# A change to a kernel

A Trainium2 kernel in raw Bass. Each change is traced through the code before it is run; then its result is given, and at the end why.

## The inputs

From the reference program:

~~~python
D_MODEL = 1024
BATCH = 1
SEQ = 1024
DEPTH = 1
DEC_BATCH = 8
DEC_SEQ = 8
PAST_LEN = 8192
PAGE_SIZE = 128
D_MIX = D_MODEL
RG_WIDTH = D_MIX // 2
RG_HEADS = 8
RG_HEAD_DIM = RG_WIDTH // RG_HEADS
CONV_WIDTH = 4
RG_C = 8.0
GLA_WIDTH = D_MIX - RG_WIDTH
GLA_HEADS = 4
GLA_DV = GLA_WIDTH // GLA_HEADS
GLA_DK = GLA_DV // 2
GLA_KEY_WIDTH = GLA_HEADS * GLA_DK
GLA_GATE_RANK = 16
GLA_GATE_NORMALIZER = 16.0
GLA_CHUNK = 32
D_FF = 2816
N_MEM = 256
XA_HEADS = 4
XA_HEAD_DIM = D_MODEL // XA_HEADS
EPS = 1e-6
OFF_RG_X = 0
OFF_RG_Y = OFF_RG_X + RG_WIDTH
OFF_Q = OFF_RG_Y + RG_WIDTH
OFF_K = OFF_Q + GLA_KEY_WIDTH
OFF_V = OFF_K + GLA_KEY_WIDTH
OFF_G = OFF_V + GLA_WIDTH
OFF_A = OFF_G + GLA_WIDTH
D_IN = OFF_A + GLA_GATE_RANK
kernel_name = "hymba_rglru_gla_macaron_memxattn_step"
~~~

The reference program's inputs, by name, type and shape:

~~~text
x_prompt: float32 [1, 1024, 1024]
x_sample: float32 [8, 8, 1024]
cache_mem_k: float32 [8, 256, 4, 256]
cache_mem_v: float32 [8, 256, 4, 256]
state_conv: float32 [8, 3, 512]
state_rglru: float32 [8, 512]
state_gla: float32 [8, 4, 64, 128]
mem_prompt: float32 [1, 256, 1024]
ffn1_norm: float32 [1024]
ffn1_w_gate: float32 [1024, 2816]
ffn1_w_up: float32 [1024, 2816]
ffn1_w_down: float32 [2816, 1024]
mix_norm: float32 [1024]
w_in: float32 [1024, 2576]
conv_w: float32 [4, 512]
conv_b: float32 [512]
rg_w_a: float32 [8, 64, 64]
rg_b_a: float32 [8, 64]
rg_w_x: float32 [8, 64, 64]
rg_b_x: float32 [8, 64]
rg_lambda: float32 [512]
rg_out_norm: float32 [512]
gla_w_a2: float32 [16, 256]
gla_b_a2: float32 [256]
gla_out_norm: float32 [128]
w_out: float32 [1024, 1024]
xattn_norm: float32 [1024]
mem_norm: float32 [1024]
w_cq: float32 [1024, 1024]
w_ck: float32 [1024, 1024]
w_cv: float32 [1024, 1024]
w_co: float32 [1024, 1024]
ffn2_norm: float32 [1024]
ffn2_w_gate: float32 [1024, 2816]
ffn2_w_up: float32 [1024, 2816]
ffn2_w_down: float32 [2816, 1024]
final_norm: float32 [1024]
~~~

## The kernel

This version passes the check below. Parts that the changes do not touch are left out, as marked.

~~~python
from contextlib import ExitStack
import concourse.bass as bass
from concourse import mybir
P = 128
D = 1024
KT = D // P
FF = 2816
FT = FF // P
SEQ, NSEQ, TS = 1024, 8, 8
SAMPLE = NSEQ * TS
TOK = SEQ + SAMPLE
MEM = 256
HEADS = 4
RANK = 16
# ... lines 15 to 17 left out
NS = [384, 384, 320]
NMAX = 384
# ... lines 20 to 35 left out
ITS = FT // 2
FFN_TILES = 6 * ITS
STAGE_TILES = {"rg": (0, 8), "gla": (8, 12), "out": (20, 8), "memk": (28, 8), "memv": (36, 8), "cq": (44, 8), "co": (52, 8)}
STAGES = [("rg", 0), ("gla", 0), ("rg", 1), ("out", 0), ("gla", 1), ("rg", 2), ("out", 1), ("gla", 2),
          ("memk", 0), ("memv", 0), ("out", 2), ("cq", 0), ("co", 0), ("cq", 1), ("co", 1), ("cq", 2), ("co", 2)]
FIRST = {}
_t = 0
for _s in STAGES:
    FIRST[_s] = _t
# ... lines 45 to 50 stand in the diff
    def __init__(self, kind, n, groups, rows, N, outs):
        self.kind, self.n, self.groups, self.rows, self.N, self.outs = kind, n, groups, rows, N, outs
        self.T = (N + P - 1) // P
NORMS = {}
AFTER_XA = [("xan", 1), ("xan", 2), ("ffn2", 0)]
def _norm(kind, n):
# ... lines 57 to 67 left out
    before = list(NORMS.values())
# ... lines 69 to 77 left out
TURN = {}
# ... lines 79 to 162 left out
def program(nc, a, out):
# ... lines 164 to 166 left out
    with ctx:
        def at(name, shape, offset, dtype=F32):
            offset = (offset + 31) // 32 * 32
            size = 4
            for s in shape[1:]:
                size *= s
            assert offset + size <= end, (name, offset + size - end)
            return nc.alloc_sbuf_tensor_at(name, shape, dtype, offset=offset), offset + size
        x, o = at("x", [P, KT, TOK], base)
        sq, o = at("sq", [P, 4, NMAX], o)
        cst, o = at("cst", [P, NC_A], o)
        vec, o = at("vec", [P, NV], o)
# ... lines 179 to 189 stand in the diff
            a_hi[n], o = at(f"a_hi{n}", [P, KT, NS[n]], o, F32R)
            a_lo[n], o = at(f"a_lo{n}", [P, KT, NS[n]], o, F32R)
        h_hi, h_lo = [None] * 2, [None] * 2
        frow, _ = at("frow", [P, 4, TOK], o)
# ... lines 194 to 197 left out
        sq_b, _ = at("sq_b", [P, 4, NMAX], o - 4 * 2 * NMAX)
# ... lines 199 to 203 left out
        S, _ = at("S", [P, 8, 2, P], hole_hi)
        qm, q = at("qm", [P, 2, KT, SAMPLE], hole_hi)
        pt0, _ = at("pt0", [P, 2 * HEADS, P], q)
        cmix, q = at("cmix", [P, NCONST - NC_A], hole_lo)
        pt1, _ = at("pt1", [P, 2 * HEADS, P], q)
# ... lines 209 to 213 left out
        pr, _ = at("pr", [P, 2, HEADS, MEM], hole_raw)
        assert q <= operands
        o = operands
        xn_hi, o = at("xn_hi", [P, KT, NMAX], o, F32R)
        xn_lo, o2 = at("xn_lo", [P, KT, NMAX], o, F32R)
# ... lines 219 to 221 left out
        s0_b, _ = at("s0_b", [P, 2, 2, P], q)
        I, _ = at("I", [P, 4, NMAX], o + 4 * 4 * NMAX)
        o = o2
        mo_lo, o2 = at("mo_lo", [P, KT, NMAX], o, F32R)
        s0_a, _ = at("s0_a", [P, NSEQ - 2, 2, P], o)
        Z, q = at("Z", [P, 2, NMAX], o)
        E_, _ = at("E_", [P, 2, NMAX], q)
        T_, _ = at("T_", [P, 4, NMAX], o + 4 * 4 * NMAX)
        osb, _ = at("osb", [P, 4, NMAX], o + 4 * 4 * NMAX)
        qa, _ = at("qa", [P, KT, NMAX], o)
# ... lines 232 to 237 left out
        memx, _ = at("memx", [P, KT, MEM], o2)
# ... lines 239 to 243 left out
        w_al_hi, o = at("w_al_hi", [P, KT, RANK], o, F32R)
# ... lines 245 to 254 left out
        R, o = at("R", [P, 4, NMAX], o)
# ... lines 256 to 266 left out
        def sem(name):
            return ctx.enter_context(nc.semaphore(name))
        raw_in = [sem(f"raw_in{k}") for k in range(6)]
        x_in = [sem(f"x_in{n}") for n in range(3)]
        const_in, mix_in, mem_in, state_in, s0_in = [sem(k) for k in ("const_in", "mix_in", "mem_in", "state_in", "s0_in")]
# ... lines 272 to 277 stand in the diff
        squared, summed, sq_used = sem("squared"), sem("summed"), sem("sq_used")
        scaled, normed = sem("scaled"), sem("normed")
        bank_full = [sem(f"bank_full{b}") for b in range(8)]
        bank_free = [sem(f"bank_free{b}") for b in range(8)]
        dve_chain, act_chain = sem("dve_chain"), sem("act_chain")
        lam_done, wal_done = sem("lam_done"), sem("wal_done")
        taps_in, taps_out = sem("taps_in"), sem("taps_out")
        conv_done, mult_ready, rg_out = sem("conv_done"), sem("mult_ready"), sem("rg_out")
        decay_done, root_mult, y_done = sem("decay_done"), sem("root_mult"), sem("y_done")
        soft_done, eneg_done, edb_done, silug_done = [sem(k) for k in ("soft_done", "eneg_done", "edb_done", "silug_done")]
        b_out, db_out, qk_out = sem("b_out"), sem("db_out"), sem("qk_out")
        max_done, pr_done, ohi_done = sem("max_done"), sem("pr_done"), sem("ohi_done")
        qm_done, ss_done, sv_done = sem("qm_done"), sem("ss_done"), sem("sv_done")
# ... lines 291 to 293 left out
        def fill_wait(eng, *key):
            b, used, _ = TURN[key]
            if used:
                eng.wait_ge(bank_free[b], used)
        def full_wait(eng, *key):
            b, _, filled = TURN[key]
# ... lines 300 to 304 left out
        def read_wait(eng, *key):
            b, used, _ = TURN[key]
# ... lines 307 to 318 left out
        GATE_UP_STEPS = 6 * ITS
        DOWNS = 3 * KT * ITS
        def wait_source(eng, kind, n):
            if kind == "ffn1":
                eng.wait_ge(x_in[n], 16)
            elif kind == "mix":
                eng.wait_ge(x_added, DOWNS - 3 * KT + KT * (n + 1))
# ... lines 326 to 335 left out
            elif kind == "ffn2":
                eng.wait_ge(evicted, FIRST["co", n] + 8)
            elif kind == "fin":
                eng.wait_ge(x_added, 2 * DOWNS - 3 * KT + KT * (n + 1))
        def squares(kind, q):
            return sq_b if kind == "fin" and q else sq
        def rows_apart(kind, n):
            return kind in ("ffn1", "fin") or kind == "ffn2" and n > 0
        @block.sync
        def _(sp):
            def load_x(n):
                sp.dma_start(x[:, :, tokens(n)], a["x"].rearrange("(k p) t -> p k t", p=P)[:, :, tokens(n)]).then_inc(x_in[n], 16)
# ... lines 348 to 368 stand in the diff
                        sp.wait_ge(ss_done, i - 2)
                    elif i - 3 == NSEQ - 1:
                        full_wait(sp, "sc", 2, 2, 1)
                    else:
# ... lines 373 to 381 stand in the diff
                    sp.dma_start(cmix[:, :], a["consts"][:, NC_A:NCONST]).then_inc(mix_in, 16)
                    sp.dma_start(bd[:, :, :], a["gates"]).then_inc(mix_in, 16)
                    sp.dma_start(w_a2[:, :], a["w_a2"]).then_inc(mix_in, 16)
                    sp.dma_start(h0[:, :, :], a["h0"]).then_inc(mix_in, 16)
                    sp.dma_start(R[:, 0, 0:KT * RANK], a["w_alow"]).then_inc(mix_in, 16)
                    sp.dma_start(taps_s[:, :, :, :], a["conv0"]).then_inc(state_in, 16)
                if t == FIRST["co", 2] + 6:
# ... lines 389 to 396 stand in the diff
                    read_wait(sp, "kv", 2, 1, 3)
                    sp.dma_start(out["s_s"][:, 0:NSEQ - 2], s0_a[:, :, :, :]).then_inc(states_stored, 16)
                    sp.dma_start(out["s_s"][:, NSEQ - 2:NSEQ], s0_b[:, :, :, :]).then_inc(states_stored, 16)
                    sp.dma_start(out["s_p"], S[:, (SEQ // CH) % 8, :, :]).then_inc(states_stored, 16)
                if t == FIRST["out", 2] + 3:
                    sp.wait_ge(evicted, FIRST["memv", 0] + 8)
                    sp.dma_start(out["mem_k"], kmem[:, :, :]).then_inc(stored, 16)
                    sp.dma_start(out["mem_v"], vmem[:, :, :]).then_inc(stored, 16)
# ... lines 405 to 413 stand in the diff
                    if h == 0:
                        sp.wait_ge(normed, p.out0 + 1)
                    else:
                        read_wait(sp, "rb", "fin", n, 0)
                    sp.dma_start(out["y"].rearrange("(k p) t -> p k t", p=P)[:, 4 * h:4 * h + 4, tokens(n)], yb[:, 4 * h:4 * h + 4, tokens(n)])\
                      .then_inc(y_stored, 16)
            sp.wait_ge(y_stored, 16 * 6)
        @block.gpsimd
        def _(pool):
            def low(slot_, count):
# ... lines 424 to 434 stand in the diff
            pool.wait_ge(evicted, FIRST["rg", 2] + 4)
# ... lines 436 to 444 stand in the diff
            def link(ins):
                chain[0] += 1
                ins.then_inc(act_chain, 1)
                act.wait_ge(act_chain, chain[0])
            def prep(slot_, uses):
                act.wait_ge(raw_in[slot_], 16 * uses)
                nc.scalar.activation(w_hi_sb[:, slot_, :], raw[:, slot_, :], ACT.Copy).then_inc(w_hi, 1)
            mix_uses = MIX_TILES // RING
# ... lines 453 to 463 stand in the diff
                    if q == 0:
                        wait_source(act, kind, n)
                        before = [k for k, v in NORMS.items() if v.index == p.index - 1]
                        if before and not rows_apart(*before[0]):
                            act.wait_ge(normed, p.out0)
                    if kind == "fin":
                        act.wait_ge(sq_used, p.sq0 + q - 1)
                        act.wait_ge(hid_done, 2 * GATE_UP_STEPS)
                    elif p.sq0 + q:
                        act.wait_ge(sq_used, p.sq0 + q)
                    nc.scalar.activation(squares(kind, q)[:, :, 0:p.N], norm_source(kind, n, q), ACT.Square).then_inc(squared, 1)
            def norm_root(kind, n):
                p = NORMS[kind, n]
                act.wait_ge(sq_used, p.sq0 + p.quads)
                m = p.groups * p.T
                if p.index >= 2:
                    act.wait_ge(scaled, p.index - 1)
                ins = nc.scalar.activation(st[:, p.index % 2, 0, 0:m], bank("st", kind, n)[:, 0:m], ACT.Sqrt, bias=vec[:, V_EPS:V_EPS + 1],
                                           scale=1.0 / (P * p.rows))
                release(ins, "st", kind, n)
            def norm(kind, n):
                norm_squares(kind, n)
                norm_root(kind, n)
            def ffn(f):
                kinds = (("ffn1", "mix"), ("ffn2", "fin"))[f]
                def step(q0, s, first):
                    _, n = ffn_step(first, s)
                    act.wait_ge(gu_done, f * GATE_UP_STEPS + q0 + s + 1)
                    if f or not first or s >= 2:
                        act.wait_ge(h_done, f * GATE_UP_STEPS + q0 + s - 1)
                    N = NS[n]
                    nc.scalar.activation(sil[:, s % 2, 0:N], ps[:, 4 + 2 * (s % 2), 0:N], ACT.Silu).then_inc(silu_done, 1)
                def body(it, first, last):
                    q0 = 6 * it
                    if first:
                        if f == 0:
# ... lines 500 to 507 stand in the diff
                        norm_root(kinds[0], 1)
                    step(q0, 0, first)
# ... lines 510 to 541 stand in the diff
                    body(it, False, False)
                body(ITS - 1, False, True)
            act.wait_ge(const_in, 32)
            ffn(0)
# ... lines 546 to 557 stand in the diff
                N = NS[n]
                if j in (4, 5):
                    if j == 4:
                        act.wait_ge(wal_done, 2)
# ... lines 562 to 596 left out
            def gla_gate(n):
                N = NS[n]
                act.wait_ge(evicted, FIRST["gla", n] + 12)
# ... lines 600 to 617 left out
            def states():
                act.wait_ge(rg_out, 3)
                act.wait_ge(taps_out, 2)
                act.dma_start(memx[:, :, :], a["mem"].rearrange("(k p) t -> p k t", p=P)).then_inc(mem_in, 16)
# ... lines 622 to 624 left out
                act.dma_start(out["conv_p"], taps_p[:, :, :]).then_inc(stored, 16)
                act.dma_start(out["conv_s"], taps_s[:, :, :, :]).then_inc(stored, 16)
# ... lines 627 to 633 stand in the diff
                        rg_act(n, j)
                    if j == 4:
# ... lines 636 to 639 left out
                    if j == 8 and n < 2:
                        norm_squares("mix", n + 1, (1,))
                if n < 2:
                    norm_root("mix", n + 1)
                gla_keys(n, 0)
                if n == 2:
                    states()
# ... lines 647 to 699 stand in the diff
                act.wait_ge(max_done, i + 1)
                if i >= 2:
                    full_wait(act, "pt", (i - 2) // TT, (i - 2) % TT, 1)
                for h in range(HEADS):
                    ins = nc.scalar.activation(pr[0:w, i % 2, h, :], bank("sc", n, t, h // 2)[0:w, (h % 2) * MEM:(h % 2 + 1) * MEM], ACT.Exp,
# ... lines 705 to 714 left out
            def out_hi(n, t):
                w = P if NPROMPT[n] > t * P else SAMPLE
                if w == P:
                    for q in range(2):
                        full_wait(act, "pv", n, t, q)
                        nc.scalar.activation(mo_hi[:, 4 * q:4 * q + 4, t * P:t * P + P],
                                             bank("pv", n, t, q)[:, :].rearrange("p (a i) -> p a i", a=4), ACT.Copy).then_inc(ohi_done, 1)
                    return
                for q in range(2):
                    full_wait(act, "pv", n, t, q)
                    ins = nc.scalar.activation(pr[0:SAMPLE, (TT * n + t) % 2, 2 * q:2 * q + 2, :],
                                               bank("pv", n, t, q)[0:SAMPLE, :].rearrange("p (a i) -> p a i", a=2), ACT.Copy)
                    release(ins, "pv", n, t, q)
                full_wait(act, "ot", 2)
                nc.scalar.activation(mo_hi[:, :, t * P:t * P + w], bank("ot", 2)[:, 0:8 * w].rearrange("p (a i) -> p a i", a=8), ACT.Copy)\
# ... lines 730 to 742 stand in the diff
                softmax(n, 2)
                probs_copy(n, 1)
                out_hi(n, 0)
# ... lines 746 to 755 stand in the diff
        @block.vector
        def _(dve):
# ... lines 758 to 782 left out
            def norm_rows(kind, n, between=None):
# ... lines 784 to 787 left out
                for half in range(p.groups * p.rows // 4):
                    for r in range(4):
                        row = 4 * half + r
# ... lines 791 to 809 left out
                    src = rowbuf
# ... lines 811 to 814 left out
                    if kind == "rgo":
                        hi, lo = mo_hi[:, 0:4, 0:N], mo_lo[:, 0:4, 0:N]
                    elif kind == "glo":
                        hi, lo = mo_hi[:, 4:8, 0:N], mo_lo[:, 4:8, 0:N]
                    elif kind in ("ffn1", "ffn2"):
                        hi, lo = a_hi[n][:, rows, :], a_lo[n][:, rows, :]
                    else:
                        hi, lo = xn_hi[:, rows, 0:N], xn_lo[:, rows, 0:N]
                    link(nc.vector.tensor_copy(hi, src))
                    nc.vector.tensor_tensor(lo, src, hi.bitcast(F32), ALU.subtract).then_inc(normed, 1)
                    dve.wait_ge(normed, p.out0 + half + 1)
                    if between and half == 0:
                        between()
            def norm_wait_free(kind, n):
                if kind == "mix" and n == 0:
                    dve.wait_ge(gu_done, GATE_UP_STEPS)
                if kind == "mix" and n:
                    dve.wait_ge(tile_done, FIRST["gla", n - 1] + 12)
                if kind == "mem":
                    dve.wait_ge(tile_done, FIRST["gla", 2] + 12)
                if kind == "rgo" and n == 2:
                    dve.wait_ge(states_stored, 16 * 3)
                if kind == "xan":
                    if n == 0:
                        dve.wait_ge(tile_done, FIRST["memv", 0] + 8)
                    else:
                        dve.wait_ge(tile_done, FIRST["cq", n - 1] + 8)
                if kind == "ffn2" and n == 0:
                    dve.wait_ge(tile_done, FIRST["cq", 2] + 8)
            def norm(kind, n):
                norm_head(kind, n)
                norm_wait_free(kind, n)
                norm_rows(kind, n)
            def ffn(f):
                G, X, Q = f * GATE_UP_STEPS, f * DOWNS, 3 * KT
                kinds = (("ffn1", "mix"), ("ffn2", "fin"))[f]
                def body(it, first, last=False):
                    q0 = 6 * it
                    for s in range(6):
# ... lines 854 to 867 left out
                        dve.wait_ge(silu_done, G + q0 + s + 1)
                        if f or not first or s >= 2:
                            dve.wait_ge(hid_done, G + q0 + s - 1)
                        nc.vector.tensor_tensor(hf[:, s % 2, 0:N], sil[:, s % 2, 0:N], ps[:, b + 1, 0:N], ALU.mult).then_inc(h_done, 1)
                        if f or not first:
                            dve.wait_ge(down_done, X + Q * it - Q + KT * (n + 1))
                        dve.wait_ge(h_done, G + q0 + s + 1)
                        nc.vector.tensor_copy(h_hi[ft][:, tokens(n)], hf[:, s % 2, 0:N]).then_inc(hhi_done, 1)
                        dve.wait_ge(hhi_done, G + q0 + s + 1)
                        nc.vector.tensor_tensor(h_lo[ft][:, tokens(n)], hf[:, s % 2, 0:N], h_hi[ft][:, tokens(n)].bitcast(F32), ALU.subtract)\
                          .then_inc(hid_done, 1)
                    for n in range(3):
                        def add(m):
                            d = X + Q * it + KT * n + m
                            dve.wait_ge(down_done, d + 1)
# ... lines 883 to 897 left out
                body(0, True)
                with dve.Fori(1, ITS - 1) as it:
# ... lines 900 to 918 stand in the diff
                    if j < 4:
                        np_ = NPROMPT[n]
                        if n == 2:
                            nc.vector.tensor_copy(xs[:, j, :, 3:3 + TS], ps[:, t % RING, np_:N].rearrange("p (b t) -> p b t", t=TS))
                        ins = nc.vector.tensor_copy(xbuf[:, j, 3:3 + np_], ps[:, t % RING, 0:np_])
# ... lines 924 to 935 left out
            def evict_values(n):
                t = FIRST["gla", n]
                dve.wait_ge(tile_done, t + 4)
# ... lines 939 to 944 left out
            def rg_conv(n):
                np_, N = NPROMPT[n], NS[n]
                dve.wait_ge(evicted, FIRST["rg", n] + 4)
# ... lines 948 to 998 left out
                ins = nc.vector.tensor_copy(al[:, 0:N], bank("low", n)[0:RANK, 0:N])
# ... lines 1000 to 1022 left out
            def gla_scaled(n):
# ... lines 1024 to 1026 left out
                dve.wait_ge(evicted, FIRST["gla", n] + 8)
# ... lines 1028 to 1073 left out
            dve.wait_ge(down_done, DOWNS)
# ... lines 1075 to 1080 left out
            dve.wait_ge(wal_done, 1)
            nc.vector.tensor_tensor(w_al_lo[:, :, :], R[:, 0, 0:KT * RANK].rearrange("p (k r) -> p k r", k=KT),
                                    w_al_hi[:, :, :].bitcast(F32), ALU.subtract).then_inc(wal_done, 1)
# ... lines 1084 to 1092 left out
            link(nc.vector.tensor_scalar(rgc[:, 4, :], vec[:, V_LAM:V_LAM + 4], -1.0, 0.0, ALU.mult, ALU.max))
            link(nc.vector.tensor_tensor(rgc[:, 3, :], rgc[:, 3, :], rgc[:, 4, :], ALU.add))
            link(nc.vector.tensor_scalar(rgc[:, 5, :], rgc[:, 3, :], 8.0, None, ALU.mult))
# ... lines 1096 to 1103 stand in the diff
                    evict("gla", n, j)
                    if n < 2 and j in (5, 10):
                        norm_sum("mix", n + 1, j // 10)
# ... lines 1107 to 1113 left out
                if n < 2:
                    norm_wait_free("mix", n + 1)
# ... lines 1116 to 1118 left out
                    norm_rows("mix", n + 1, first_half_of_tile_1)
# ... lines 1120 to 1135 left out
                else:
# ... lines 1137 to 1140 left out
                    norm_wait_free("mem", 0)
# ... lines 1142 to 1154 left out
                    for j in range(5, 8):
                        evict("memk", 0, j)
                    norm_head("glo", n)
# ... lines 1158 to 1165 stand in the diff
                        ins.then_inc(evicted, 4)
                    norm_sum("xan", 0, 0)
                for j in range(8 if n < 2 else 4):
# ... lines 1169 to 1207 left out
            def sample_queries(lo, hi):
                if lo == 0:
                    dve.wait_ge(evicted, FIRST["cq", 2] + 8)
# ... lines 1211 to 1218 left out
            norm_wait_free("xan", 0)
# ... lines 1220 to 1222 left out
            for n in range(3):
                beside = AFTER_XA[n]
# ... lines 1225 to 1242 left out
                norm_wait_free(*beside)
# ... lines 1244 to 1248 left out
            dve.wait_ge(evicted, MIX_TILES)
# ... lines 1250 to 1255 left out
        def _(pe):
# ... lines 1257 to 1276 left out
            def norm_spread(kind, n):
                p = NORMS[kind, n]
                if kind == "mix" and n:
                    pe.wait_ge(evicted, FIRST["gla", n - 1] + 12)
# ... lines 1281 to 1289 left out
            def norm(kind, n):
                norm_stats(kind, n)
# ... lines 1292 to 1298 stand in the diff
                        ft, n = ffn_step(first, s)
                        if first and s == 0 and f == 0:
                            norm("ffn1", 0)
                        if first and s in (0, 2):
                            norm_stats(kinds[0], n + 1, (0,))
                        if first and ft == 0:
                            pe.wait_ge(normed, NORMS[kinds[0], n].out0 + 1)
                        if n == 0:
                            pe.wait_ge(w_lo, T0 + 6 * it + 2 * ft + 2)
                        if f or not first or s >= 2:
                            pe.wait_ge(h_done, G + 6 * it + s - 1)
                        for u in range(2):
                            w = 2 * ft + u
                            for k in range(KT):
                                if first and ft == 0 and u == 0 and k == 4:
                                    pe.wait_ge(normed, NORMS[kinds[0], n].out0 + 2)
                                c = slice(k * P, k * P + P)
                                ins = split_mm(ps[:, 4 + 2 * (s % 2) + u, 0:NS[n]], w_hi_sb[:, w, c], w_lo_sb[:, w, c],
                                               a_hi[n][:, k, :], a_lo[n][:, k, :], k == 0, k == KT - 1)
                            if u:
                                ins.then_inc(gu_done, 1)
                            if first and s in (0, 2) and u == 0:
                                norm_stats(kinds[0], n + 1, (1,))
                            if first and s in (0, 2) and u:
                                norm_spread(kinds[0], n + 1)
                    pe.wait_ge(w_lo, T0 + 6 * it + 6)
                    for n in range(3):
                        pe.wait_ge(hid_done, G + 6 * it + (2 * n + 2 if first else 3 + n + 1))
                        for m in range(KT):
                            if last and n == 1 and m == 4:
                                pe.wait_ge(h_done, G + GATE_UP_STEPS)
                                norm_stats(kinds[1], 0, (0,))
                            if last and n == 2 and m == 4:
                                norm_spread(kinds[1], 0)
                            if f or not first or KT * n + m >= 4:
                                pe.wait_ge(x_added, X + Q * it + KT * n + m - 3)
                            c = slice(m * P, m * P + P)
                            for ft in range(2):
                                ins = split_mm(ps[:, m % 4, 0:NS[n]], w_hi_sb[:, 4 + ft, c], w_lo_sb[:, 4 + ft, c],
                                               h_hi[ft][:, tokens(n)], h_lo[ft][:, tokens(n)], ft == 0, ft == 1)
                            ins.then_inc(down_done, 1)
                        if last and n == 1:
                            norm_stats(kinds[1], 0, (1,))
                body(0, True)
# ... lines 1343 to 1350 stand in the diff
                    if norm_of and k in (0, 4):
                        pe.wait_ge(normed, NORMS[norm_of].out0 + k // 4 + 1)
                    c = slice(k * P, k * P + P)
                    ins = split_mm(ps[:, k4, 0:N], w_hi_sb[:, k4, c], w_lo_sb[:, k4, c], hi[:, k, 0:N], lo[:, k, 0:N],
                                   k == 0, k == KT - 1)
                ins.then_inc(tile_done, 1)
# ... lines 1357 to 1371 stand in the diff
                        for i in range((N + P - 1) // P):
                            r = slice(i * P, min(N, i * P + P))
                            w = r.stop - r.start
                            nc.tensor.matmul(ps[0:w, i, :], hi[:, k, r], w_hi_sb[:, k4, c], start=(k == 0), stop=False)
                            nc.tensor.matmul(ps[0:w, i, :], lo[:, k, r], w_hi_sb[:, k4, c], start=False, stop=False)
                            ins = nc.tensor.matmul(ps[0:w, i, :], hi[:, k, r], w_lo_sb[:, k4, c], start=False, stop=(k == KT - 1))
                    ins.then_inc(tile_done, 1)
# ... lines 1379 to 1384 left out
            def low_rank(n):
                N = NS[n]
                if n == 0:
                    pe.wait_ge(wal_done, 2)
                fill_wait(pe, "low", n)
# ... lines 1390 to 1393 left out
            def decay_logits(n):
                N = NS[n]
                read_wait(pe, "low", n)
# ... lines 1397 to 1414 left out
                        ins = nc.tensor.matmul(bank("at", n, t, e)[0:w, p * w:p * w + w], qk[rows, 2 + p, cols], qk[rows, p, cols],
                                               start=True, stop=True)
# ... lines 1417 to 1431 left out
            def gla_b(n, t):
# ... lines 1433 to 1448 left out
                for p in range(2):
                    for at_, width, state in parts:
                        last = p == 1 and at_ + width == w
# ... lines 1452 to 1471 left out
            pe.wait_ge(x_added, DOWNS)
            tiles(FIRST["rg", 0], 2, xn_hi, xn_lo, NS[0], ("mix", 0))
            for n in range(3):
                low_rank(n)
                token_tiles(FIRST["gla", n], xn_hi, xn_lo, NS[n])
                decay_logits(n)
                gates(n)
                tiles(FIRST["gla", n] + 4, 1, xn_hi, xn_lo, NS[n])
                if n < 2:
                    norm_stats("mix", n + 1, (0,))
                tiles(FIRST["gla", n] + 8, 1, xn_hi, xn_lo, NS[n])
                if n < 2:
                    norm_stats("mix", n + 1, (1,))
                    norm_spread("mix", n + 1)
                gla_a(n, 0)
                gla_a(n, 1)
                if n == 2:
                    pe.wait_ge(evicted, FIRST["gla", 2] + 12)
                    norm_stats("mem", 0, (0,))
# ... lines 1491 to 1497 stand in the diff
                    norm_stats("rgo", n)
                    gla_b(n, 1)
# ... lines 1500 to 1509 left out
                else:
                    norm_stats("mem", 0, (1,))
                    gla_a(n, 2)
# ... lines 1513 to 1519 stand in the diff
                    gla_sample_kv(0, 4)
                    memk_tile(2)
# ... lines 1522 to 1542 left out
            def scores(n, t):
                i = TT * n + t
                if t == 0:
                    pe.wait_ge(evicted, FIRST["cq", n] + 8)
# ... lines 1547 to 1623 left out
            for n in range(3):
                beside = AFTER_XA[n]
                tiles(FIRST["cq", n], 1, xn_hi, xn_lo, NS[n], ("xan", n))
                norm_stats(*beside, (0,))
                tiles(FIRST["cq", n] + 4, 1, xn_hi, xn_lo, NS[n])
# ... lines 1629 to 1650 left out
                    tiles(FIRST["co", n], 2, mo_hi, mo_lo, NS[n])
                else:
                    tiles(FIRST["co", n], 2, mo_hi, mo_lo, NS[n])
# ... lines 1654 to 1659 left out
def kernel(**inputs):
# ... lines 1661 to 1673 left out
    rg, q, k, v, g, low = np.split(w_in, [1024, 1280, 1536, 2048, 2560], axis=1)
    mix_tiles = np.concatenate([tiles(rg), wide(v), tiles(q), tiles(k), tiles(g), tiles(i["w_out"]), tiles(i["w_ck"]), wide(i["w_cv"]),
# ... lines 1676 to 1733 left out
~~~

## The check

Each version is built for the chip and then run in the instruction-level simulator with its race detector on. The run must end, and the outputs must be finite and agree with the reference within bounds. A version can fail by a data race, a semaphore race, a deadlock, NaN or inf, wrong values, a read of memory that it has not written, or a refusal by the build. The simulator fills memory that was never written with NaN and refuses most reads of bytes that still belong to an earlier tile.

## Change 1, to the kernel above

~~~diff
--- before.py
+++ after.py
@@ -45,6 +45,9 @@
     _t += STAGE_TILES[_s[0]][1]
 MIX_TILES = _t
 RING = 4
+ROWS = sum(v[1] for v in STAGE_TILES.values())
+STAGED = ROWS // (ITS - 1)
+assert STAGED * (ITS - 1) == ROWS and STAGED == 6
 def ffn_step(first, s):
     return (s % 2, s // 2) if first else (s // 3, s % 3)
 class Norm:
@@ -179,11 +182,14 @@
         rgc, o = at("rgc", [P, 8, 4], o)
         st, o = at("st", [P, 2, 2, 12], o)
         o = (o + 63) // 64 * 64
-        w_hi_sb, o = at("w_hi_sb", [P, 6, 1024], o, F32R)
-        ffn_lo = o
-        w_lo_sb, o = at("w_lo_sb", [P, 6, 1024], o, F32R)
-        raw, o = at("raw", [P, 6, 1024], o)
-        operands = o
+        w_sb, ffn_end = at("w_sb", [P, 2, 6, 1024], o, F32R)
+        w_raw, _ = at("w_raw", [P, 2, 6, 1024], o)
+        w_hi_sb, w_lo_sb, raw = w_sb[:, 0], w_sb[:, 1], w_raw[:, 1]
+        ffn_lo = o + 6 * 4096
+        st_w, _ = at("st_w", [P, 3, 2, 1024], ffn_end, F32R)
+        st_raw, operands = at("st_raw", [P, 3, 2, 1024], ffn_end)
+        o = operands
+        split = nc.dram_tensor("split", [ROWS, P, 2, 1024], F32, kind="Internal").ap()
         yb, _ = at("yb", [P, KT, TOK], operands)
         a_hi, a_lo = [None] * 3, [None] * 3
         for n in range(3):
@@ -272,6 +278,8 @@
         kc_in = [sem(f"kc_in{k}") for k in range(3)]
         stored, states_stored, y_stored = sem("stored"), sem("states_stored"), sem("y_stored")
         w_hi, w_lo = sem("w_hi"), sem("w_lo")
+        stage_in, stage_out = [sem(f"stage_in{k}") for k in range(3)], [sem(f"stage_out{k}") for k in range(3)]
+        stage_hi, stage_lo = sem("stage_hi"), sem("stage_lo")
         gu_done, silu_done, h_done, hhi_done, hid_done = [sem(k) for k in ("gu_done", "silu_done", "h_done", "hhi_done", "hid_done")]
         down_done, x_added = sem("down_done"), sem("x_added")
         tile_done, evicted = sem("tile_done"), sem("evicted")
@@ -348,21 +356,54 @@
             load_x(0)
             sp.dma_start(cst[:, :], a["consts"][:, 0:NC_A]).then_inc(const_in, 16)
             sp.dma_start(vec[:, 0:NV], a["vectors"]).then_inc(const_in, 16)
-            def ffn_loads(f, it, first):
+            def ffn_load(f, it, k):
                 src = [a[f"ffn{f + 1}_{w}"] for w in ("gate", "up", "gate", "up", "down", "down")]
+                half = (0, 0, 1, 1, 0, 1)[k]
+                sp.dma_start(raw[:, k, :], src[k][bass.ds(2 * it + half, 1), :, :].rearrange("a p n -> p (a n)")).then_inc(raw_in[k], 16)
+            def stage_load(it, j):
+                if not (isinstance(it, int) and it == 0 and j < 3):
+                    sp.wait_ge(stage_out[j % 3], 16 * (2 * it + j // 3))
+                sp.dma_start(st_raw[:, j % 3, 1, :], a["mix_tiles"][bass.ds(STAGED * it + j, 1), :, :].rearrange("a p n -> p (a n)"))\
+                  .then_inc(stage_in[j % 3], 16)
+            def stage_store(it, j):
+                sp.wait_ge(stage_lo, STAGED * it + j + 1)
+                sp.dma_start(split[bass.ds(STAGED * it + j, 1), :, :, :].rearrange("a p h n -> p (a h) n"), st_w[:, j % 3, :, :].bitcast(F32))\
+                  .then_inc(stage_out[j % 3], 16)
+            def ffn_loads(f):
+                G, X = f * GATE_UP_STEPS, f * DOWNS
                 for k in range(6):
-                    if not first:
-                        sp.wait_ge(w_lo, f * (FFN_TILES + MIX_TILES) + 6 * it + k - 5)
-                    elif f and k < RING:
-                        sp.wait_ge(w_lo, FFN_TILES + MIX_TILES - RING + k + 1)
+                    if f and k < RING:
+                        sp.wait_ge(tile_done, MIX_TILES - RING + k + 1)
                     elif f and k == RING:
                         sp.wait_ge(evicted, MIX_TILES)
                         sp.wait_ge(stored, 16 * 5)
                     elif k in (2, 4):
                         load_x(k // 2)
-                    half = (0, 0, 1, 1, 0, 1)[k]
-                    sp.dma_start(raw[:, k, :], src[k][bass.ds(2 * it + half, 1), :, :].rearrange("a p n -> p (a n)"))\
-                      .then_inc(raw_in[k], 16)
+                    ffn_load(f, 0, k)
+                def body(it, first):
+                    if f == 0:
+                        for j in range(3):
+                            stage_load(it, j)
+                    sp.wait_ge(gu_done, G + 6 * it + (5 if first else 3))
+                    ffn_load(f, it + 1, 0)
+                    ffn_load(f, it + 1, 1)
+                    if f == 0:
+                        for j in range(3):
+                            stage_store(it, j)
+                        for j in range(3, 6):
+                            stage_load(it, j)
+                    sp.wait_ge(gu_done, G + 6 * it + 6)
+                    ffn_load(f, it + 1, 2)
+                    ffn_load(f, it + 1, 3)
+                    if f == 0:
+                        for j in range(3, 6):
+                            stage_store(it, j)
+                    sp.wait_ge(down_done, X + 3 * KT * (it + 1))
+                    ffn_load(f, it + 1, 4)
+                    ffn_load(f, it + 1, 5)
+                body(0, True)
+                with sp.Fori(1, ITS - 1) as it:
+                    body(it, False)
             def cache_loads():
                 for i in range(3, 2 * NSEQ):
                     if i - 3 < NSEQ - 1:
@@ -373,9 +414,9 @@
                         sp.wait_ge(sv_done, i - 2 - NSEQ)
                     src = a["cache_k"][i, :, :] if i < NSEQ else a["cache_v"][i - NSEQ, :, :]
                     sp.dma_start(kc[:, i % 3, :], src).then_inc(kc_in[i % 3], 16)
-            ffn_loads(0, 0, True)
-            with sp.Fori(1, ITS) as it:
-                ffn_loads(0, it, False)
+            ffn_loads(0)
+            for k in range(3):
+                sp.wait_ge(stage_out[k], 16 * 2 * (ITS - 1))
             for t in range(MIX_TILES):
                 if t == 4:
                     sp.wait_ge(down_done, DOWNS)
@@ -389,8 +430,11 @@
                     cache_loads()
                 stage = max((s for s in STAGES if FIRST[s] <= t), key=lambda s: FIRST[s])
                 row = STAGE_TILES[stage[0]][0] + t - FIRST[stage]
-                sp.wait_ge(w_lo, FFN_TILES + t - RING + 1 if t >= RING else FFN_TILES - 6 + t + 1)
-                sp.dma_start(raw[:, t % RING, :], a["mix_tiles"][row, :, :]).then_inc(raw_in[t % RING], 16)
+                if t < RING:
+                    sp.wait_ge(gu_done, GATE_UP_STEPS)
+                else:
+                    sp.wait_ge(tile_done, t - RING + 1)
+                sp.dma_start(w_raw[:, :, t % RING, :], split[row, :, :, :]).then_inc(raw_in[t % RING], 16)
                 if t == FIRST["memk", 0] + 7:
                     for b in range(NSEQ):
                         read_wait(sp, "kvs", b)
@@ -405,9 +449,7 @@
                 if t == FIRST["cq", 2]:
                     for i in range(3):
                         sp.dma_start(kc[:, i, :], a["cache_k"][i, :, :]).then_inc(kc_in[i], 16)
-            ffn_loads(1, 0, True)
-            with sp.Fori(1, ITS) as it:
-                ffn_loads(1, it, False)
+            ffn_loads(1)
             for n in range(3):
                 p = NORMS["fin", n]
                 for h in range(2):
@@ -424,11 +466,28 @@
                 pool.wait_ge(w_hi, count)
                 nc.gpsimd.tensor_tensor(w_lo_sb[:, slot_, :], raw[:, slot_, :], w_hi_sb[:, slot_, :].bitcast(F32), ALU.subtract)\
                   .then_inc(w_lo, 1)
-            with pool.Fori(0, ITS) as it:
-                for k in range(6):
-                    low(k, 6 * it + k + 1)
-            for k in range(3):
-                low(k, FFN_TILES + k + 1)
+            def stage_low(it, j):
+                pool.wait_ge(stage_hi, STAGED * it + j + 1)
+                nc.gpsimd.tensor_tensor(st_w[:, j % 3, 1, :], st_raw[:, j % 3, 1, :], st_w[:, j % 3, 0, :].bitcast(F32), ALU.subtract)\
+                  .then_inc(stage_lo, 1)
+            def ffn(f):
+                before = f * FFN_TILES
+                for k in range(4):
+                    low(k, before + k + 1)
+                with pool.Fori(0, ITS - 1) as it:
+                    low(4, before + 6 * it + 5)
+                    low(5, before + 6 * it + 6)
+                    if f == 0:
+                        for j in range(3):
+                            stage_low(it, j)
+                    for k in range(4):
+                        low(k, before + 6 * it + 7 + k)
+                    if f == 0:
+                        for j in range(3, 6):
+                            stage_low(it, j)
+                low(4, before + 6 * ITS - 1)
+                low(5, before + 6 * ITS)
+            ffn(0)
             pool.wait_ge(state_in, 16)
             nc.gpsimd.tensor_copy(xs[:, :, :, 0:3], taps_s[:, :, :, :]).then_inc(taps_in, 1)
             pool.wait_ge(taps_in, 1)
@@ -436,9 +495,7 @@
             nc.gpsimd.tensor_copy(taps_s[:, :, :, :], xs[:, :, :, TS:TS + 3]).then_inc(taps_out, 1)
             nc.gpsimd.tensor_copy(taps_p[:, :, :], xbuf[:, :, NPROMPT[2]:NPROMPT[2] + 3]).then_inc(taps_out, 1)
             pool.wait_ge(w_lo, FFN_TILES + MIX_TILES)
-            with pool.Fori(0, ITS) as it:
-                for k in range(6):
-                    low(k, FFN_TILES + MIX_TILES + 6 * it + k + 1)
+            ffn(1)
         @block.scalar
         def _(act):
             chain = [0]
@@ -453,11 +510,9 @@
             def ffn_prep(f, it, k):
                 before = f * (ITS + (mix_uses if k < RING else 0))
                 prep(k, before + it + 1)
-            def mix_prep(t):
-                if t < MIX_TILES:
-                    if t >= RING:
-                        act.wait_ge(tile_done, t - RING + 1)
-                    prep(t % RING, ITS + t // RING + 1)
+            def stage_prep(it, j):
+                act.wait_ge(stage_in[j % 3], 16 * (2 * it + j // 3 + 1))
+                nc.scalar.activation(st_w[:, j % 3, 0, :], st_raw[:, j % 3, 1, :], ACT.Copy).then_inc(stage_hi, 1)
             def norm_squares(kind, n, quads=(0, 1)):
                 p = NORMS[kind, n]
                 for q in quads[:p.quads]:
@@ -500,8 +555,6 @@
                             norm("ffn1", 0)
                             norm_squares("ffn1", 1, (0,))
                         for k in range(4):
-                            if f:
-                                act.wait_ge(tile_done, MIX_TILES - RING + k + 1)
                             ffn_prep(f, 0, k)
                             if k == (3 if f else 1):
                                 norm_squares(kinds[0], 1, (1,))
@@ -510,32 +563,30 @@
                     if first:
                         norm_squares(kinds[0], 2, (0,))
                     for k in (4, 5):
-                        if not first:
-                            act.wait_ge(down_done, f * DOWNS + 3 * KT * it)
                         ffn_prep(f, it, k)
                         if first and k == 5:
                             norm_squares(kinds[0], 2, (1,))
                             norm_root(kinds[0], 2)
                         step(q0, k - 3, first)
+                    if f == 0 and not last:
+                        for j in range(3):
+                            stage_prep(it, j)
                     step(q0, 3, first)
                     if not (first or last):
-                        act.wait_ge(gu_done, f * GATE_UP_STEPS + q0 + 3)
                         ffn_prep(f, it + 1, 0)
                     step(q0, 4, first)
                     if not last:
                         if first:
-                            act.wait_ge(gu_done, f * GATE_UP_STEPS + q0 + 5)
                             ffn_prep(f, it + 1, 0)
                         ffn_prep(f, it + 1, 1)
                     step(q0, 5, first)
                     if not last:
-                        act.wait_ge(gu_done, f * GATE_UP_STEPS + q0 + 6)
                         ffn_prep(f, it + 1, 2)
                         ffn_prep(f, it + 1, 3)
+                        if f == 0:
+                            for j in range(3, 6):
+                                stage_prep(it, j)
                     else:
-                        if f == 0:
-                            for t in range(3):
-                                mix_prep(t)
                         norm(kinds[1], 0)
                 body(0, True, False)
                 with act.Fori(1, ITS - 1) as it:
@@ -546,12 +597,8 @@
             lam = vec[:, V_LAM:V_LAM + 4]
             link(nc.scalar.activation(rgc[:, 0, :], lam, ACT.Abs))
             nc.scalar.activation(rgc[:, 1, :], rgc[:, 0, :], ACT.Exp, scale=-1.0).then_inc(lam_done, 1)
-            for t in range(8):
-                mix_prep(FIRST["rg", 0] + t + 3)
-                if t == 4:
-                    act.wait_ge(mix_in, 16 * 5)
-                    nc.scalar.activation(w_al_hi[:, :, :], R[:, 0, 0:KT * RANK].rearrange("p (k r) -> p k r", k=KT), ACT.Copy)\
-                      .then_inc(wal_done, 1)
+            act.wait_ge(mix_in, 16 * 5)
+            nc.scalar.activation(w_al_hi[:, :, :], R[:, 0, 0:KT * RANK].rearrange("p (k r) -> p k r", k=KT), ACT.Copy).then_inc(wal_done, 1)
             act.wait_ge(lam_done, 2)
             nc.scalar.activation(rgc[:, 3, :], rgc[:, 2, :], ACT.Ln).then_inc(lam_done, 1)
             def rg_act(n, j):
@@ -627,7 +674,6 @@
                 act.dma_start(out["h"], hlast[:, :, :]).then_inc(stored, 16)
             for n in range(3):
                 for j in range(12):
-                    mix_prep(FIRST["gla", n] + j + 3)
                     if j == 3 and n < 2:
                         norm_squares("mix", n + 1, (0,))
                     if j != 5:
@@ -647,53 +693,27 @@
                 gla_keys(n, 1)
                 gla_gate(n)
                 if n < 2:
-                    tile = FIRST["rg", n + 1] + 3
-                    mix_prep(tile)
                     gla_outs(n, 0)
                     norm_squares("rgo", n)
-                    mix_prep(tile + 1)
                     gla_keys(n, 2)
-                    mix_prep(tile + 2)
                     gla_outs(n, 1)
                     norm_root("rgo", n)
-                    mix_prep(tile + 3)
                     gla_outs(n, 2)
-                    mix_prep(tile + 4)
                     norm_squares("glo", n)
-                    mix_prep(tile + 5)
                     norm_root("glo", n)
-                    mix_prep(tile + 6)
-                    mix_prep(tile + 7)
                 else:
-                    tile = FIRST["memk", 0] + 3
-                    mix_prep(tile)
                     norm_squares("mem", 0, (0,))
                     gla_outs(n, 0)
                     norm_squares("mem", 0, (1,))
                     gla_keys(n, 2)
                     norm_root("mem", 0)
                     gla_outs(n, 1)
-                    mix_prep(tile + 1)
                     gla_outs(n, 2)
-                    mix_prep(tile + 2)
-                    mix_prep(tile + 3)
                     norm_squares("rgo", n)
-                    mix_prep(tile + 4)
                     norm_root("rgo", n)
-                    mix_prep(tile + 5)
-                    mix_prep(tile + 6)
                     norm_squares("glo", n)
-                    mix_prep(tile + 7)
                     norm_root("glo", n)
-                    for j in range(8, 16):
-                        mix_prep(tile + j)
-                    norm_squares("xan", 0, (0,))
-                for j in range(8):
-                    mix_prep(FIRST["out", n] + j + 3)
-                    if n == 2 and j == 1:
-                        norm_squares("xan", 0, (1,))
-                    if n == 2 and j == 4:
-                        norm_root("xan", 0)
+                    norm("xan", 0)
             def softmax(n, t):
                 w = P if NPROMPT[n] > t * P else SAMPLE
                 i = TT * n + t
@@ -730,13 +750,7 @@
                   .then_inc(ohi_done, 1)
             for n in range(3):
                 beside = AFTER_XA[n]
-                for j in range(8):
-                    mix_prep(FIRST["cq", n] + j + 3)
-                    if j == 1:
-                        norm_squares(*beside, (0,))
-                    if j == 5:
-                        norm_squares(*beside, (1,))
-                norm_root(*beside)
+                norm(*beside)
                 softmax(n, 0)
                 softmax(n, 1)
                 probs_copy(n, 0)
@@ -746,10 +760,7 @@
                 probs_copy(n, 2)
                 out_hi(n, 1)
                 out_hi(n, 2)
-                for j in range(8):
-                    mix_prep(FIRST["co", n] + j + 3)
-                    if n == 2 and j == 3:
-                        norm_squares("ffn2", 1, (0,))
+            norm_squares("ffn2", 1, (0,))
             ffn(1)
             norm("fin", 1)
             norm("fin", 2)
@@ -900,19 +911,9 @@
                     body(it, False)
                 body(ITS - 1, False, True)
             ffn(0)
-            def mix_low(t):
-                if t >= MIX_TILES:
-                    return
-                k = t % RING
-                dve.wait_ge(w_hi, FFN_TILES + t + 1)
-                if t == 3:
-                    dve.wait_ge(w_lo, FFN_TILES + 3)
-                nc.vector.tensor_tensor(w_lo_sb[:, k, :], raw[:, k, :], w_hi_sb[:, k, :].bitcast(F32), ALU.subtract).then_inc(w_lo, 1)
             def evict(kind, n, j):
                 t = FIRST[kind, n] + j
                 N = NS[n]
-                if not (kind == "gla" and j < 4):
-                    mix_low(t + 3)
                 dve.wait_ge(tile_done, t + 1)
                 src = ps[:, t % RING, 0:N]
                 if kind == "rg":
@@ -1096,8 +1097,6 @@
             nc.vector.tensor_scalar(rgc[:, 6, :], rgc[:, 3, :], -8.0, None, ALU.mult).then_inc(lam_done, 1)
             for n in range(3):
                 low_rank(n)
-                for j in range(3, 7):
-                    mix_low(FIRST["gla", n] + j)
                 evict_values(n)
                 z_vec(n)
                 for j in range(4, 12):
@@ -1158,8 +1157,6 @@
                     norm_rows("glo", n)
                     for half in range(2):
                         t = FIRST["memv", 0] + 4 * half
-                        for j in range(3, 7):
-                            mix_low(t + j)
                         dve.wait_ge(tile_done, t + 4)
                         for i in range(2):
                             ins = nc.vector.tensor_copy(vmem[:, i, 512 * half:512 * half + 512], ps[:, i, :])
@@ -1292,7 +1289,7 @@
                 norm_spread(kind, n)
             def ffn(f):
                 kinds = (("ffn1", "mix"), ("ffn2", "fin"))[f]
-                T0 = f * (FFN_TILES + MIX_TILES)
+                T0 = f * FFN_TILES
                 G, X, Q = f * GATE_UP_STEPS, f * DOWNS, 3 * KT
                 def body(it, first, last=False):
                     for s in range(6):
@@ -1343,8 +1340,10 @@
                 with pe.Fori(1, ITS - 1) as it:
                     body(it, False)
                 body(ITS - 1, False, True)
-            def tile(t, k4, hi, lo, N, norm_of=None):
-                pe.wait_ge(w_lo, t + FFN_TILES + 1)
+            def weights_wait(k4, group):
+                pe.wait_ge(raw_in[k4], 16 * (ITS + group + 1))
+            def tile(t, k4, group, hi, lo, N, norm_of=None):
+                weights_wait(k4, group)
                 if not (isinstance(t, int) and t < 4):
                     pe.wait_ge(evicted, t - 3)
                 for k in range(KT):
@@ -1357,15 +1356,15 @@
             def tiles(first, groups, hi, lo, N, norm_of=None):
                 if first < 4 or groups == 1:
                     for t in range(first, first + RING * groups):
-                        tile(t, t % RING, hi, lo, N, norm_of if t == first else None)
+                        tile(t, t % RING, t // RING, hi, lo, N, norm_of if t == first else None)
                 else:
                     with pe.Fori(0, groups) as g:
                         for k4 in range(RING):
-                            tile(first + RING * g + k4, k4, hi, lo, N)
+                            tile(first + RING * g + k4, k4, first // RING + g, hi, lo, N)
             def token_tiles(first, hi, lo, N):
                 pe.wait_ge(evicted, first)
                 for k4 in range(4):
-                    pe.wait_ge(w_lo, FFN_TILES + first + k4 + 1)
+                    weights_wait(k4, first // RING)
                     for kk in range(2):
                         k = 2 * k4 + kk
                         c = slice(kk * 512, kk * 512 + 512)
@@ -1491,7 +1490,7 @@
                 gla_b(n, 0)
                 if n < 2:
                     def rg_tile(j):
-                        tile(FIRST["rg", n + 1] + j, j % RING, xn_hi, xn_lo, NS[n + 1], None if j else ("mix", n + 1))
+                        tile(FIRST["rg", n + 1] + j, j % RING, (FIRST["rg", n + 1] + j) // RING, xn_hi, xn_lo, NS[n + 1], None if j else ("mix", n + 1))
                     rg_tile(0)
                     gla_a(n, 2)
                     rg_tile(1)
@@ -1513,7 +1512,7 @@
                     norm_spread("mem", 0)
                     gla_b(n, 1)
                     def memk_tile(j):
-                        tile(FIRST["memk", 0] + j, j % RING, xn_hi, xn_lo, MEM, None if j else ("mem", 0))
+                        tile(FIRST["memk", 0] + j, j % RING, (FIRST["memk", 0] + j) // RING, xn_hi, xn_lo, MEM, None if j else ("mem", 0))
                     memk_tile(0)
                     gla_b(n, 2)
                     memk_tile(1)
~~~

### Trace

1. The diff, in order.
 - Constants: ROWS, STAGED and an assert.
 - SBUF: `w_sb`/`w_raw` share bytes, so `raw` is now the same bytes as `w_lo_sb`. `st_w`/`st_raw` take the old raw area. New DRAM tensor `split`.
 - Semaphores: stage_in[3], stage_out[3], stage_hi, stage_lo.
 - SP: new `ffn_loads`, with stage loads and stores. A wait on stage_out follows it. Mix tiles load from `split` into both halves of slots 0 to 3, gated by gu_done/tile_done.
 - Pool: `stage_low` and `ffn(f)` replace the old loops.
 - ACT: `mix_prep` removed, `stage_prep` added, several gu_done/down_done/tile_done waits dropped, norm calls regrouped.
 - DVE: `mix_low` and its calls removed.
 - PE: T0 becomes `f * FFN_TILES`, and tile waits move from w_lo to raw_in.

2. Constants. FT = 22, ITS = 11, FFN_TILES = 66. ROWS = 8+12+8+8+8+8+8 = 60, and 60/10 = 6, so the assert holds. MIX_TILES: rg 24, gla 36, out 24, memk 8, memv 8, cq 24, co 24 = 148, which is 37 groups of four.

3. Space. Old: 3 × 24576 bytes from `o`. New: `w_sb` is 2·6·4096 = 49152, and `st_w` is 3·2·4096 = 24576. `operands` is unchanged, and so is `ffn_lo = o + 6 * 4096`. No growth. The formulas for hole_hi, hole_lo and hole_raw are left out. If hole_raw is still slots 4 and 5 of the third area, it falls on st slot 2, used only in ffn(0).

4. Can a load of `raw` overwrite a `w_lo` that PE still reads? Outside the first trip, gate/up steps s = 0..2 use slots 0 and 1 and end at gu_done G+6it+3; in the first trip ft = 0 last occurs at s = 4, so 5. SP waits `G + 6 * it + (5 if first else 3)`. Slots 2 and 3 wait for +6. Slots 4 and 5 wait for down_done X+24(it+1). SP loads it+1 for it = 0..9, so trips 1..10 are covered. ACT writes `w_hi` only after raw_in, which follows those waits, so the dropped ACT waits are covered.

5. The in-place subtraction: Pool waits `w_hi` at the count, reads `raw` and `w_hi`, and writes the same bytes as `w_lo`. ACT read `raw` before it raised w_hi. PE waits w_lo. This closes elementwise. GpSimd with SBUF operands only is legal.

6. Staging counts. In trip it, j: SP waits stage_out[j%3] ≥ 16(2it + j//3). Trip 0, j=3: 16, one store done. Trip 5, j=0: 160, ten stores. Trip 9, j=5: 16·19 = 304. ACT waits stage_in[j%3] at 16(2it+j//3+1): 16, then 320 at the end. stage_hi and stage_lo run 6it+j+1, up to 60. Each slot's store is issued after stage_lo, and its next load after stage_out, so neither DMA semaphore has two transfers in flight. The final `sp.wait_ge(stage_out[k], 16 * 2 * (ITS - 1))` is 320 = 20 stores. DRAM reads of `split` therefore follow full completion, the wait the Trainium skill's page on DMA asks for, since one queue does not order a store against a later load.

7. Does staging deadlock? SP trip it: loads 0..2, gu_done wait, weights 0 and 1, stores 0..2, loads 3..5, gu_done wait, weights 2 and 3, stores 3..5, down_done wait. ACT's first three stage_preps come before step 3 and need only loads 0..2. Its last three come after prep 3 of it+1 and need SP loads 3..5, which need stores 0..2, which need Pool's first three stage_lows after low(5). Pool's order `low(4), low(5), stage 0..2, low 0..3, stage 3..5` matches ACT's. No cycle.

8. Dtypes: the store source is `.bitcast(F32)` and mix loads go to `w_raw`, an F32 view, so no DMA casts. HWDGE on SP is legal. Shapes are [P,2,1024] on both sides.

9. Mix tiles. t < 4 waits gu_done 66, so slots 0..3 are no longer read. t ≥ 4 waits tile_done t−3. PE waits raw_in[k4] ≥ 16(11+group+1): group 0 gives 192, the twelfth load; group 36 gives 768, the 48th. ACT in ffn(1) waits before = 11+37 = 48 earlier uses for k < 4, hence 784. Consistent.

10. ffn(1) loads: k < 4 waits tile_done 145..148; k = 4 waits evicted 148 and stored 80. The raw slot 4 bytes are now the hole_lo buffers `cmix` and `pt1`; PE reads of `pt1` precede the last co tile, and evicted 148 follows that. No failure seen.

11. Who increments w_lo now? Formerly Pool raised it for 66 FFN slices and mix tiles 0..2, and DVE's `mix_low` for tiles 3..147, which gave 66+148 = 214. The diff removes both mix sources: `for k in range(3): low(k, FFN_TILES + k + 1)` and the whole `mix_low`. The remaining increment is inside Pool's `low`, called from Pool's `ffn`: 4 + 10·6 + 2 = 66 times for f = 0.

12. Which waits still use the old total? PE's T0 was changed from `f * (FFN_TILES + MIX_TILES)` to `f * FFN_TILES`. Pool's `before = f * FFN_TILES` also uses the new scale. But the context line just before `ffn(1)` on Pool stays: `pool.wait_ge(w_lo, FFN_TILES + MIX_TILES)`, a wait for 214. At that point w_lo stands at 66. Even both FFNs together would give only 132, and the second 66 sit behind this wait on the same queue.

13. Could a left-out line raise w_lo? A leftover `mix_low` call would name a removed function. DVE no longer touches mix weights, ACT does so only in `stage_prep`, and PE's tiles no longer wait w_lo. Nothing printed supplies the 148, and PE's T0 of 66 shows that none are expected.

14. Consequence: ACT in ffn(1) raises w_hi to 67 and beyond, Pool never runs low(0), and PE waits at `pe.wait_ge(w_lo, T0 + 6 * it + 2 * ft + 2)` = 68 for ever. gu_done stays at 66, SP waits there in body(0) for 71, and DVE and ACT starve.

15. Remaining places: ACT's `norm("xan", 0)` and `norm(*beside)` keep the order of squares and root. Much of the matching DVE and PE code is left out; nothing printed shows a cycle. The ACT copy to `w_al_hi` waits mix_in 80, which SP issues at t = 4 after down_done, with no dependence on ACT's work behind that copy.

16. Weighing: staging, aliasing and mix loads close as far as printed. The stale Pool wait for 214, against a count of 66, cannot be met on any schedule. The forecast is a hang at the entry of the second FFN, with no earlier race found.

Verdict before the run: it deadlocks (chance of passing: 3 in 100).

### Result

The version read memory that it had not written, or went out of bounds.

~~~text
RuntimeError: Attempt to read data for sbuf tensor w_sb_55 (id: 12) accessed memory that's potentially conflicting with
  - w_raw_56 (line 177, 
~~~

## Trying a fix

The message says that a read through `w_sb` met bytes held by the overlapping tensor `w_raw`; line 177 is where `at` allocates, and the rest is cut. In the FFN each `raw` load is overwritten by Pool through `w_lo_sb` before PE reads. The changed mix load, `sp.dma_start(w_raw[:, :, t % RING, :], ...)`, leaves both halves written through `w_raw`, and `tile` then reads them through `w_hi_sb` and `w_lo_sb`, views of `w_sb`. The load must write through `w_sb`, viewed as F32 so that nothing is cast. The store already reads `st_w` that way, and each staging half is last written through `st_w`. Steps 11 to 14 found a second fault: Pool awaits `w_lo` 214, while the count stops at 66.

~~~diff
--- before.py
+++ after.py
@@ -435,5 +435,5 @@
                 else:
                     sp.wait_ge(tile_done, t - RING + 1)
-                sp.dma_start(w_raw[:, :, t % RING, :], split[row, :, :, :]).then_inc(raw_in[t % RING], 16)
+                sp.dma_start(w_sb[:, :, t % RING, :].bitcast(F32), split[row, :, :, :]).then_inc(raw_in[t % RING], 16)
                 if t == FIRST["memk", 0] + 7:
                     for b in range(NSEQ):
@@ -495,5 +495,4 @@
             nc.gpsimd.tensor_copy(taps_s[:, :, :, :], xs[:, :, :, TS:TS + 3]).then_inc(taps_out, 1)
             nc.gpsimd.tensor_copy(taps_p[:, :, :], xbuf[:, :, NPROMPT[2]:NPROMPT[2] + 3]).then_inc(taps_out, 1)
-            pool.wait_ge(w_lo, FFN_TILES + MIX_TILES)
             ffn(1)
         @block.scalar
~~~

PE now reads mix weights through the tensor that the DMA wrote, with the same bytes and shape. Without the stale wait, Pool's second FFN is still ordered by `w_hi` 67 onward, behind `raw_in` and the last `tile_done` counts. The main risks are a build refusal of a bitcast DMA destination for F32R operands, a coarser ownership rule than bytes, and a race in left-out code that the removed preparations had ordered. Passing is more likely than not. Chance of passing: 66 in 100.

The patched version deadlocked.

~~~text
DeadlockException: Deadlock detected!
simulate(): machine quiescent with 50 timeline(s) still parked — deadlock:
  core 0 I-10026: parked on DeviceAcquire { device: Engine { engine: PE, component: WAIT_STAGE }, role: OTHER, parts: DeviceParts { mask: 65535, mode: 0 } }
  core 0 I-10026: parked on SemWait { wait: SyncWait { sync_type: semaphore, id: 114, ant_name: Some("kc_in0"), wait_mode: sem_ge_imm, wait_value: Some(32), wait_reg: None }, receive_overhead_ns: 29 }
  core 0 I-10027: parked on DeviceAcquire { device: Engine { engine: PE, component: WAIT_STAGE }, role: OTHER, parts: DeviceParts { mask: 65535, mode: 0 } }
  core 0 I-10028: parked on DeviceAcquire { device: Engine { engine: PE, component: WAIT_STAGE }, role: OTHER, parts: DeviceParts { mask: 65535, mode: 0 } }
[cut]
~~~

### A second try, on top of the first

The first fault is gone: the run passed the mix tile reads that had been refused, and another fault that it hid now shows. PE waits for `kc_in0` at 32, the second load of `kc` slot 0. That load is i = 3 of `cache_loads`, which SP calls at `t == FIRST["co", 2] + 6`. To get there SP loads tile co+4, whose changed wait is `tile_done` FIRST["co", 2] + 1, so PE must finish the first co tile. PE likely runs the sample caches before that tile, so both wait forever. The old wait on `w_lo` followed the split, which ran three tiles ahead of PE. The call has to come before the first wait on a co tile. At `+ 4` it follows the loads of co tiles 0 to 3, which need only the cq tiles.

~~~diff
--- before.py
+++ after.py
@@ -427,5 +427,5 @@
                     sp.dma_start(R[:, 0, 0:KT * RANK], a["w_alow"]).then_inc(mix_in, 16)
                     sp.dma_start(taps_s[:, :, :, :], a["conv0"]).then_inc(state_in, 16)
-                if t == FIRST["co", 2] + 6:
+                if t == FIRST["co", 2] + 4:
                     cache_loads()
                 stage = max((s for s in STAGES if FIRST[s] <= t), key=lambda s: FIRST[s])
~~~

At `+ 4` SP has waited only for `tile_done` FIRST["co", 2], all cq tiles, which PE completes before the caches. Loads i = 3 to 15 then follow `ss_done` and `sv_done`, and the first four co tiles are already requested, so no cycle remains there. `kc_in` counts do not change. The second FFN has not yet been reached, so a race or a hang in it could still show, but its printed counts agree. Chance of passing: 75 in 100.

The patched version passed the check.

The run confirms that the three patched places together pass the check; it was not run on a chip. The load edit only satisfies tensor ownership and moves the same bytes; the other two cure hangs. The deleted Pool wait was never tested alone. PE's place for the cache work was inferred from left-out lines. Load i = 10 waits through `full_wait(sp, "sc", 2, 2, 1)`, not `ss_done` or `sv_done`. Given up: loading co tiles 4 and 5 ahead of `cache_loads()`.

## Why change 1 failed

The deciding rule comes from the check: most reads of bytes still owned by another tensor are refused, whatever the semaphores order. Before the change `raw` had its own area, and ACT and Pool or DVE wrote the operands under their own names. On a chip this access would do no harm by the code, since the full semaphore count precedes the read and both types are 4 bytes wide; not run.

The rule behind the hang at `kc_in0`: a load queue may not wait for a consumer's step that cannot come before a load later on that queue. The old gate on `w_lo` followed the split and let SP reach `cache_loads()`; a gate on `tile_done` does not. This hang would also occur on a chip, by the code.

The trace in hindsight. Step 8 went wrong. It noted that "mix loads go to `w_raw`, an F32 view", tested for a cast, the queue and the shapes, and never asked which name PE reads. Step 5 is true, but it covers only the FFN slices; the same question was not put to the mix tiles. Step 16 is false where it says that aliasing and mix loads close, and so it missed a failure that by the code is met at the first mix tile.

The hang in steps 11 to 14 recounts correctly. It lies at the second FFN, after both failures shown by the runs, and would by the code harm a chip as well. No run reached it with the wait in place; the patched version deletes that wait.

The trace also missed the hang that the first try exposed. Step 9 called the mix gates consistent, step 15 found no cycle, and step 16 placed the first hang at the second FFN. Recounting the gate for t = 144, tile_done 141, against the call at t = 146 and the loads that the caches need would have raised the question. The PE lines between are left out, so its order is inferred, but the deadlock at `kc_in0` and the pass with the call moved to t = 144 bear it out.

Step 10 states that raw slot 4 holds `cmix` and `pt1`, yet step 3 had recorded that the formula for `hole_lo` is left out; that was an assumption.

To carry over. When two tensor names lie over the same SBUF bytes, check for each read that its last writer used the reader's name, besides checking the semaphore order. When a change moves a load's gate to a later event, check what else waits behind that load on the same queue.
